# A change to a kernel

A Trainium2 kernel in raw Bass. Each change is traced through the code before it is run; then its result is given, and at the end why.

## The inputs

From the reference program:

~~~python
D_MODEL = 1024
BATCH = 1
SEQ = 512
DEPTH = 1
N_HEADS = 8
HEAD_DIM = 64
ATTN_WIDTH = N_HEADS * HEAD_DIM
MOBA_BLOCK = 256
MOBA_TOPK = 3
Q_CHUNK = 128
POOL_WINDOWS = (2, 4, 8, 16)
N_POOL_GROUPS = len(POOL_WINDOWS)
POOL_WIDTH = D_MODEL // 2
POOL_GROUP_IN = POOL_WIDTH // N_POOL_GROUPS
POOL_GROUP_OUT = D_MODEL // N_POOL_GROUPS
N_BRANCHES = 2
IN_PROJ_WIDTH = 3 * ATTN_WIDTH + POOL_WIDTH + N_BRANCHES * D_MODEL
N_EXPERT_GROUPS = 4
EXPERTS_PER_GROUP = 8
N_EXPERTS = N_EXPERT_GROUPS * EXPERTS_PER_GROUP
TOP_K_INNER = 2
EXPERT_HIDDEN = 256
N_ADA = 6
EPS = 1e-6
kernel_name = "hybrid_moba_pool_hiermoe_adaln"
_drawn_inputs = setup_inputs
def setup_inputs(seed: int = 0) -> dict:
    key = jax.random.key(seed)
    ks = jax.random.split(key, 24)
    f32 = jnp.float32
    L, D = DEPTH, D_MODEL
    def nrm(k, shape, s):
        return jax.random.normal(k, shape, f32) * s
    return {
        "x": nrm(ks[0], (BATCH, SEQ, D), 1.0),
        "c": nrm(ks[1], (BATCH, D), 1.0),
        "w_ada": nrm(ks[2], (L, D, N_ADA * D), 0.5 * D ** -0.5),
        "b_ada": nrm(ks[3], (L, N_ADA * D), 0.01),
        "norm1": 1.0 + nrm(ks[4], (L, D), 0.05),
        "w_in": nrm(ks[5], (L, D, IN_PROJ_WIDTH), D ** -0.5),
        "q_norm": 1.0 + nrm(ks[6], (L, HEAD_DIM), 0.05),
        "k_norm": 1.0 + nrm(ks[7], (L, HEAD_DIM), 0.05),
        "w_attn_up": nrm(ks[8], (L, ATTN_WIDTH, D), ATTN_WIDTH ** -0.5),
        "w_pool": nrm(ks[9], (L, N_POOL_GROUPS, POOL_GROUP_IN, POOL_GROUP_OUT), POOL_GROUP_IN ** -0.5),
        "pool_scale": 1.0 + nrm(ks[10], (L, D), 0.1),
        "w_out": nrm(ks[11], (L, D, D), D ** -0.5),
        "norm2": 1.0 + nrm(ks[12], (L, D), 0.05),
        "w_router_g": nrm(ks[13], (L, D, N_EXPERT_GROUPS), D ** -0.5),
        "b_router_g": nrm(ks[14], (L, N_EXPERT_GROUPS), 0.01),
        "w_router_e": nrm(ks[15], (L, D, N_EXPERTS), D ** -0.5),
        "b_router_e": nrm(ks[16], (L, N_EXPERTS), 0.01),
        "w1": nrm(ks[17], (L, N_EXPERT_GROUPS, EXPERTS_PER_GROUP, D, EXPERT_HIDDEN), D ** -0.5),
        "w3": nrm(ks[18], (L, N_EXPERT_GROUPS, EXPERTS_PER_GROUP, D, EXPERT_HIDDEN), D ** -0.5),
        "w2": nrm(ks[19], (L, N_EXPERT_GROUPS, EXPERTS_PER_GROUP, EXPERT_HIDDEN, D), EXPERT_HIDDEN ** -0.5),
    }
def setup_inputs(seed=0):
    import zlib
    import numpy as np
    out = dict(_drawn_inputs(seed))
    spreads = {}
    factors = {'b_ada': 4.5,
     'norm1': 5.324,
     'q_norm': 8.0,
     'k_norm': 8.0,
     'pool_scale': 3.319,
     'norm2': 3.939,
     'b_router_g': 8.0,
     'b_router_e': 8.0}
    for name, (base, spread) in spreads.items():
        noise = np.random.default_rng([zlib.crc32(name.encode()), seed]).standard_normal(out[name].shape)
        drawn = base * np.exp(spread * noise) if base else spread * noise
        out[name] = __import__('jax').numpy.asarray(drawn.astype(out[name].dtype))
    for name, factor in factors.items():
        out[name] = (out[name] * factor).astype(out[name].dtype)
    return out
~~~

## The kernel

This version passes the check below. Parts that the changes do not touch are left out, as marked.

~~~python
from contextlib import ExitStack
import concourse.bass as bass
from concourse import mybir
F32 = mybir.dt.float32
F32R = mybir.dt.float32r
BF16 = mybir.dt.bfloat16
I32 = mybir.dt.int32
ALU = mybir.AluOpType
ACT = mybir.ActivationFunctionType
AX = mybir.AxisListType
P = 128
T, D = 512, 1024
TT, KT = T // P, D // P
# ... lines 14 to 16 left out
PW = D // 2
WINDOWS = (2, 4, 8, 16)
NG, EPG = 4, 8
E = NG * EPG
F = 256
FT = F // P
SLOTS = 64
PAIRS = E // 2
MAXB = 2 * T // SLOTS
EPS = 1e-6
# ... lines 27 to 34 stand in the diff
def hybrid_trunk(nc, x, c, w_ada, b_ada, norm1, w_in, q_norm, k_norm, w_attn_up, w_pool, pool_scale, w_out,
                 norm2, w_router_g, b_router_g, w_router_e, b_router_e, w1, w3, w2, out):
# ... lines 37 to 46 left out
    xn2_d = nc.dram_tensor("xn2_scratch", (T, D), F32).ap()
    y_d = nc.dram_tensor("y_scratch", (2 * T, D), F32).ap()
    y2_d = nc.dram_tensor("y_overflow", (2 * T, D), F32).ap()
    ctx = ExitStack()
    with ctx:
        def sb(name, shape, dt=F32):
            return ctx.enter_context(nc.sbuf_tensor(name, shape, dt))
        def sem(name):
            return ctx.enter_context(nc.semaphore(name))
        bank = ctx.enter_context(nc.psum_tensor("bank", [P, 8, CH], F32))
        xs = sb("xs", [P, TT, D])
        hT_at = nc.sbuf_base
        hT = sb("hT", [P, KT, T])
# ... lines 60 to 62 left out
        g2b = sb("g2b", [P, D])
# ... lines 64 to 69 left out
        ident = sb("ident", [P, P])
        ones = sb("ones", [P, P])
# ... lines 72 to 90 left out
        gidx = sb("gidx", [P, PAIRS], I32)
# ... lines 92 to 115 left out
        def carve(base, start, *shape):
            n = 1
            for s in shape:
                n *= s
            v = base[:, start:start + n]
            names = "abcd"[:len(shape)]
            if len(shape) == 1:
                return v
            return v.rearrange(f"p ({' '.join(names)}) -> p {' '.join(names)}", **dict(zip(names[1:], shape[1:])))
# ... lines 125 to 128 left out
        slot = [carve(AR, 0, 4096), OU[:, 0:4096], OU[:, 4096:8192], carve(AR, 4096, 4096),
                carve(AR, 18432, 4096)]
        qT = carve(AR, 8192, HP, T)
        kT = carve(AR, 10240, HP, T)
        vt = carve(AR, 12288, TT, AW)
        pT = carve(AR, 14336, 4, T)
        attnT = carve(AR, 16384, HP, T)
        sg = carve(AR, 18432, KT, T)
        qn = carve(AR, 22528, 2, AW)
        PT = carve(AR, 22528, 2, 2, TT, P)
        pw = sg[:, 2:4, :].rearrange("p a (b n) -> p (a b) n", b=2)
        ptmp = [sg[:, 4, :], sg[:, 5, :]]
        rows = acc[:, 0, 0:CH]
# ... lines 142 to 144 left out
        h2T = probs[:, :, :, :].rearrange("p a b c -> p (a b c)").rearrange("p (u k t) -> p u k t", u=2, k=KT)
        IDX_GROUPS = [range(0, 2), range(2, PAIRS)]
# ... lines 147 to 154 stand in the diff
            e_ = 2 * len(qs)
            place.append([b[:, 0:e_ * SLOTS // 2].bitcast(BF16).rearrange("p (e s) -> p e s", e=e_) for b in starts])
        absb = carve(PR, 0, 2, CH)
        th = carve(g1b[:, :], 0, 2, FT, SLOTS)
        sl = carve(g1b[:, :], 256, 2, FT, SLOTS)
        hid = carve(g1b[:, :], 512, 2, FT, SLOTS)
# ... lines 161 to 165 left out
        w13 = [carve(r, 2048 if s == 1 else 0, 2, KT, F) for s, r in enumerate(ring)]
        w2s = [carve(r, 0 if s == 1 else 4096, FT, D) for s, r in enumerate(ring)]
# ... lines 168 to 174 stand in the diff
        cparts = sm[:, 36:60].bitcast(BF16).rearrange("p (t e c) -> p t e c", t=TT, c=3)
        RT = acc[:, :, :].rearrange("p a b -> p (a b)")
        def worker(base, size):
            used = [0]
            def take(*shape):
# ... lines 180 to 184 left out
                return carve(base, used[0] - n, *shape)
            return take
        work = worker(RT, 2 * D)
        lg = work(TT, NG + E)
        geq, goh, gdif, gexp, gpen = (work(TT, NG) for _ in range(5))
        gbest, gscore, gsum, best1, best2, score1, edif = (work(TT) for _ in range(7))
        em, eq1, maskf, rm = (work(TT, E) for _ in range(4))
        maskm, oh2b = (work(TT * E // 2).bitcast(BF16).rearrange("p (t e) -> p t e", t=TT) for _ in range(2))
        tok1, tokg = (work(PAIRS) for _ in range(2))
        work = worker(route[:, :], ROUTE)
        oh1, oh2, rk = (work(TT, E) for _ in range(3))
        cnt = work(E)
        nx = [work(E) for _ in range(3)]
# ... lines 198 to 201 left out
        ysb = [carve(PR, 1024, D), carve(RT, 0, D), carve(RT, D, D)]
# ... lines 203 to 225 left out
        silu_ready = sem("silu_ready")
# ... lines 227 to 290 left out
        idx_psum = sem("idx_psum")
        idx_ready = sem("idx_ready")
# ... lines 293 to 299 stand in the diff
        ab_done = sem("ab_done")
        ab_drained = sem("ab_drained")
        st_done = sem("st_done")
        th_ready = sem("th_ready")
        hid_ready = sem("hid_ready")
        y_done = sem("y_done")
        y_drained = sem("y_drained")
        y_stored = [sem(f"y_stored{i}") for i in range(3)]
# ... lines 308 to 346 left out
        def overflow_count(eng):
            eng.wait_ge(xtab_ready, 1)
            return eng.value_load(xtab[0:1, MAXB:MAXB + 1], min_val=0, max_val=MAXB)
        def overflow_blocks(eng, n, body, before=None, after=None):
            with eng.If(n > 0):
                if before:
                    before()
                with eng.Fori(0, n) as b:
# ... lines 355 to 374 stand in the diff
                + [("A", m) for m in range(KT)])
        side_no = {k: n for n, k in enumerate(SIDE)}
# ... lines 377 to 382 left out
        def drained(eng, u):
            if u < U_V:
                eng.wait_ge(unit_drained_dve, u + 1)
            else:
                eng.wait_ge(unit_drained_act, u - U_V + 1)
        @block.sync
        def _(sp):
            sp.dma_start(cols[:, C_, :], c.rearrange("b (p k) -> (b p) k", k=KT)).then_inc(c_loaded, 16)
            for n, k in enumerate(CHUNKS):
# ... lines 392 to 394 left out
                if n >= 4:
# ... lines 396 to 407 left out
                    elif old in ADA_NOW:
# ... lines 409 to 413 left out
                if k[0] == "ada":
                    src = ada_v[:, 4 * k[2]:4 * k[2] + 4, D * k[1]:D * (k[1] + 1)]
                    dst = slot[SLOT[n]].rearrange("p (k n) -> p k n", k=4)
                elif k[0] == "in":
                    src = win_v[:, :, CH * k[1]:CH * (k[1] + 1)]
                    dst = slot[SLOT[n]].rearrange("p (k n) -> p k n", k=KT)
                elif k[0] == "up":
                    src = wup_v
                    dst = slot[SLOT[n]].rearrange("p (k n) -> p k n", k=HP)
                else:
                    src = wout_v[:, :, CH * k[1]:CH * (k[1] + 1)]
# ... lines 425 to 427 left out
            def load13(e, s):
                sp.dma_start(w13[s][:, 0].rearrange("p k f -> p (k f)"), w1_v[e]).then_inc(w13_loaded[s], 16)
# ... lines 430 to 443 stand in the diff
            load2(3, 3)
            sp.wait_ge(yo_done, TT)
            load13(1, 1)
            load13(4, 4)
            for t in range(TT):
                if t == TT - 1:
                    sp.wait_ge(yo_done, 2 * TT)
                    load2(1, 1)
                sp.wait_ge(xn2_ready, t + 1)
                sp.dma_start(xn2_d[P * t:P * (t + 1), :], xn2[:, t, :]).then_inc(xn2_stored[t], 16)
            load13(2, 2)
            load2(2, 2)
            load2(4, 4)
            load13(5, 5)
            sp.wait_ge(ab_done, 1)
            load13(RING, 0)
            sp.wait_ge(idx_psum, 2)
            load2(5, 5)
            sp.wait_ge(ab_done, 2)
            load13(RING + 1, 1)
# ... lines 464 to 472 stand in the diff
                                 (w3_v, w13[0][:, 1].rearrange("p k f -> p (k f)")),
# ... lines 474 to 481 left out
            def overflow_zeros():
                sp.wait_ge(x_zeros, 1)
                sp.dma_start(y2_d.rearrange("(p n) d -> p n d", p=P),
                             ysb[1].unsqueeze(1).broadcast_to([P, 2 * T // P, D])).then_inc(y2_zeroed, 16)
# ... lines 486 to 489 left out
            for i in range(3):
                sp.wait_ge(y_stored[i], 16 * len(range(i, STORED, 3)))
            rows_of(y_d, yg_loaded)
            n_over = overflow_count(sp)
            sp.wait_ge(y_done, PAIRS)
# ... lines 495 to 501 left out
        def _(pe):
            mm = nc.tensor.matmul
# ... lines 504 to 590 left out
            def side(*k):
# ... lines 592 to 616 left out
                else:
# ... lines 618 to 623 left out
                    for kk in range(HP):
                        last = mm(bank[:, b, :], wu[:, kk, P * m:P * (m + 1)], attnT[:, kk, :],
                                  start=kk == 0, stop=kk == HP - 1)
                last.then_inc(side_done, 1)
            def ada_rows(v, part_half):
# ... lines 629 to 631 left out
                for kk in range(4):
                    k = 4 * part_half + kk
                    for h in range(2):
                        r = 32 * (2 * v + h)
                        last = mm(bank[r:r + 1, 7, :], cols[:, C_, k:k + 1], w[:, kk, CH * h:CH * (h + 1)],
                                  start=k == 0, stop=k == KT - 1, tile_position=(0, r))
                last.then_inc(ada_rows_done, 1)
            def ada_columns(v):
                pe.wait_ge(ada_rows_out, 2 * v + 2)
                for h in range(2):
                    r = 32 * (2 * v + h)
                    for m in range(KT):
                        last = mm(bank[SLOTS * h:SLOTS * (h + 1), 6, 8 * v + m:8 * v + m + 1],
                                  rows[r:r + 1, m:CH:KT], ones[r:r + 1, 0:1], start=True, stop=True,
# ... lines 646 to 651 stand in the diff
            pe.wait_ge(consts_ready, 1)
# ... lines 653 to 655 left out
            ada_rows(1, 0)
# ... lines 657 to 662 stand in the diff
            for u in range(UNITS):
# ... lines 664 to 698 left out
            def h2_transposes(t):
# ... lines 700 to 703 left out
                for k in range(KT):
                    last = nc.tensor.transpose(bank[:, 2 + 2 * (t % 2) + k % 2, P * (k // 2):P * (k // 2 + 1)],
                                               xn2[:, t, k:D:KT], ident[:, :])
                last.then_inc(h2T_psum, 1)
            def router(t):
# ... lines 709 to 711 left out
                for k in range(KT):
                    mm(o, h2T[:, t % 2, k, :], wr[:, k, :], start=k == 0, stop=False)
                mm(o, ones[0:1, :], br[:, :], start=False, stop=True).then_inc(logits_ready, 1)
# ... lines 715 to 717 left out
            for t in range(TT):
                project(t, 1)
                if t >= 1:
# ... lines 721 to 729 stand in the diff
                    mm(bank[:, 7, 32 * t:32 * (t + 1)], onesb[:, :], maskm[:, s, :], start=s == 0, stop=False)
                mm(bank[:, 7, 32 * t:32 * (t + 1)], lowb[:, :], maskm[:, t, :], start=t == 0, stop=True)
# ... lines 732 to 740 stand in the diff
                            lhs = place[g][t][:, e:e + 2, :].rearrange("p e s -> p (e s)")
                            last = mm(idx_bank(g)[:, 4 * q + c:4 * q + c + 2], lhs, rhs[:, t, :],
                                      start=t == 0, stop=t == TT - 1)
                    if q >= STORED:
                        i = q - STORED
                        for t in range(TT):
                            e = 2 * (q - IDX_GROUPS[g][0])
                            lhs = place[g][t][:, e:e + 2, :].rearrange("p e s -> p (e s)")
# ... lines 749 to 797 stand in the diff
                        for x, s in enumerate(slots):
# ... lines 799 to 814 stand in the diff
                    last = mm(bank[:, n, :], spreadT[:, i, t, :], yHL[:, i, part, w],
                              start=i == 0 and part == 0, stop=i == LAST - 1 and part == 1)
                if i == LAST - 1:
# ... lines 818 to 831 stand in the diff
            for n in range(6, 8):
# ... lines 833 to 837 left out
            def overflow(b):
                pe.wait_ge(x_place, b + 1)
                for n in range(2 * TT):
                    mm(bank[0:SLOTS, 0, 0:2], xplace[:, n, :], tokc[:, n % TT, :],
                       start=n == 0, stop=n == 2 * TT - 1)
                for n in range(TT, 2 * TT):
                    last = mm(bank[0:SLOTS, 0, 2:3], xplace[:, n, :], onesb[:, 0:1],
# ... lines 845 to 847 left out
                for k in range(KT):
                    last = nc.tensor.transpose(bank[:, k // 4, P * (k % 4):P * (k % 4 + 1)],
                                               xg[:, 0, k:D:KT], ident[:, :])
                last.then_inc(x_rowsT, 1)
                pe.wait_ge(x_in, b + 1)
# ... lines 853 to 859 stand in the diff
                for w in range(2):
                    for ft in range(FT):
                        last = mm(bank[:, 4, SLOTS * (2 * w + ft):SLOTS * (2 * w + ft + 1)],
# ... lines 863 to 865 left out
                for ft in range(FT):
                    for h in range(2):
                        last = mm(bank[0:SLOTS, 6 + h, :], hid[:, 0, ft, :],
                                  w2s[0][:, ft, CH * h:CH * (h + 1)], start=ft == 0, stop=ft == FT - 1)
                last.then_inc(x_y, 1)
            overflow_blocks(pe, counts[0], overflow)
        @block.scalar
        def _(act):
            sc = nc.scalar
# ... lines 875 to 882 left out
            sc.activation(cth, cols[:, C_, :], ACT.Tanh, scale=0.5).then_inc(cact_ready, 1)
            for t in range(TT):
                act.wait_ge(x_loaded[t], 16)
                sc.activation(xn[:, t, :], xs[:, t, :], ACT.Square, accum_out=st[:, t:t + 1]).then_inc(x_sq, 1)
# ... lines 887 to 911 left out
            def weights_high(u):
# ... lines 913 to 918 left out
                sc.copy(wH[:, u % 2], unit_weights(u)).then_inc(wH_ready, 1)
            for u in range(UNITS):
# ... lines 921 to 923 left out
                if u in (1, U_V - 1):
# ... lines 925 to 929 left out
                    for k in range(KT):
# ... lines 931 to 934 left out
                        sc.copy(cH[:, k, :], w[:, k, :]).then_inc(cH_ready, 1)
                if u == 2:
                    act.wait_ge(hT_dve, 4)
                    act.wait_ge(ada_rows_done, 4)
                    for k in range(KT):
                        sc.copy(hH[:, k, :], hT[:, k, :]).then_inc(hH_ready, 1)
# ... lines 941 to 945 left out
                if u == 0:
                    act.dma_start(g1b[:, :], b_ada[0, 2 * D:3 * D].partition_broadcast(P)).then_inc(g_bias_loaded, 16)
                    act.dma_start(g2b[:, :], b_ada[0, 5 * D:6 * D].partition_broadcast(P)).then_inc(g_bias_loaded, 16)
                if u < U_V:
                    if u >= 1:
                        act.wait_ge(qk_var, u)
                    sc.activation(sqbuf, bank[:, u % 2, :], ACT.Square).then_inc(qk_sq, 1)
                elif u < U_P:
                    sc.copy(vt[:, u - U_V, :], bank[:, u % 2, :]).then_inc(unit_drained_act, 1)
                elif u < U_GP:
                    sc.copy(pT[:, u - U_P, :], bank[:, u % 2, :]).then_inc(unit_drained_act, 1)
                else:
# ... lines 958 to 961 left out
                    sc.activation(sg[:, to, :], bank[:, u % 2, :], ACT.Tanh, scale=0.5).then_inc(unit_drained_act, 1)
                if 0 <= a - 2 < STEPS:
                    attend_out(a - 2)
            def out_weights_high(h, ks):
# ... lines 966 to 968 left out
                for k in ks:
                    sc.copy(w_out_high(h, k), w[:, k, :]).then_inc(oH_ready, 1)
            def merged_high(m):
                act.wait_ge(side_drained, side_no[("A", m)] + 1)
                sc.copy(mH[:, m, :], mergedT[:, m, :]).then_inc(mH_ready, 1)
# ... lines 974 to 983 left out
            def square(t):
# ... lines 985 to 987 left out
                sc.activation(xn2[:, t, :], xs[:, t, :], ACT.Square,
                              accum_out=st[:, 8 + t:9 + t]).then_inc(x1_sq, 1)
            def modulate(t):
# ... lines 991 to 995 left out
                for k in range(1, KT, 2):
                    last = sc.activation(h2T[:, t % 2, k, :],
                                         bank[:, 3 + 2 * (t % 2), P * (k // 2):P * (k // 2 + 1)], ACT.Identity,
# ... lines 999 to 1005 left out
            act.wait_ge(exp_in, 1)
# ... lines 1007 to 1032 stand in the diff
                w = slice(CH * h, CH * (h + 1))
                act.wait_ge(*((y_drained, STORED + 1) if i == 0 else (y_last, h + 1)))
                sc.copy(yHL[:, i, 0, w], ysb[(STORED + i) % 3][:, w]).then_inc(yH_ready, 1)
            counts = []
            def near_end():
                counts.append(overflow_count(act))
# ... lines 1039 to 1046 stand in the diff
                act.wait_ge(x_ab, b + 1)
                sc.copy(absb[:, 0, :], bank[:, 2, :]).then_inc(x_ab_drained, 1)
                act.wait_ge(x_st, b + 1)
                sc.activation(th[:, 0].rearrange("p f s -> p (f s)"), bank[:, 4, 0:FT * SLOTS],
                              ACT.Tanh, scale=0.5).then_inc(x_th, 1)
            overflow_blocks(act, counts[0], overflow)
        @block.vector
        def _(dve):
            v = nc.vector
            count = [0]
            def link(ins):
                count[0] += 1
                ins.then_inc(chain, 1)
                dve.wait_ge(chain, count[0])
# ... lines 1061 to 1090 left out
            v.tensor_scalar(st[:, 4:8], st[:, 0:4], 1.0 / D, EPS, ALU.mult, ALU.add).then_inc(x_var, 1)
# ... lines 1092 to 1122 left out
            def qk_norm(u):
# ... lines 1124 to 1128 left out
                dve.wait_ge(chain, count[0])
# ... lines 1130 to 1325 left out
            def indices(g):
                a, b = IDX_GROUPS[g][0], IDX_GROUPS[g][-1] + 1
                dve.wait_ge(idx_psum, g + 1)
# ... lines 1329 to 1333 left out
                v.tensor_copy(gidx[:, a:b], tokg[:, a:b]).then_inc(idx_ready, 1)
# ... lines 1335 to 1353 left out
                        v.tensor_reduce(cws[r, i:i + 1], bank[r, 7, a:a + 3], AX.X, ALU.add)
                v.tensor_copy(toks, tokg[:, STORED:PAIRS])
# ... lines 1356 to 1392 stand in the diff
                dve.wait_ge(y_done, q + 1)
                dve.wait_ge(y_stored[q % 3], 16 * (q // 3))
                for h in range(2):
                    w = slice(CH * h, CH * (h + 1))
                    last = v.scalar_tensor_tensor(out=ysb[q % 3][:, w], in0=bank[:, 6 + h, :], scalar=cws[:, i:i + 1],
                                                  in1=g2b[:, w], op0=ALU.mult, op1=ALU.mult)
# ... lines 1399 to 1402 left out
            def y_low(i, h):
                w = slice(CH * h, CH * (h + 1))
                dve.wait_ge(yH_ready, 2 * i + h + 1)
                last = v.tensor_tensor(yHL[:, i, 1, w], ysb[(STORED + i) % 3][:, w], yHL[:, i, 0, w].bitcast(F32),
# ... lines 1407 to 1416 left out
            counts = []
            def near_end():
                counts.append(overflow_count(dve))
# ... lines 1420 to 1422 left out
                for i in range(LAST):
                    last = v.tensor_scalar(spreadT[:, i].rearrange("p t q -> p (t q)"), iota_t, toks[:, i:i + 1], None,
                                           ALU.is_equal)
# ... lines 1426 to 1439 stand in the diff
            dve.wait_ge(exp_out, 2)
            link(v.tensor_scalar(best1, edif, 1.0, None, ALU.add))
            link(v.reciprocal(best1, best1))
# ... lines 1443 to 1449 stand in the diff
            def overflow_counts():
                link(v.tensor_scalar(nx[0], cnt, float(SLOTS), None, ALU.is_gt))
                for m in range(2, T // SLOTS):
# ... lines 1453 to 1482 left out
                link(v.tensor_tensor(rk, rk, xem, ALU.add))
# ... lines 1484 to 1490 stand in the diff
            for h in range(2):
                y_low(1, h)
            for n in range(2 * TT):
                t, w = n % TT, slice(CH * (n // TT), CH * (n // TT + 1))
                dve.wait_ge(spread_done, n + 1)
                v.tensor_tensor(xs[:, t, w], bank[:, n, :], xs[:, t, w], ALU.add).then_inc(out_ready, 1)
            def overflow(b):
# ... lines 1498 to 1519 left out
                dve.wait_ge(x_steps, 6 * b + 6)
# ... lines 1521 to 1527 stand in the diff
                v.scalar_tensor_tensor(out=sl[:, 0].rearrange("p f s -> p (f s)"),
# ... lines 1529 to 1536 left out
                for h in range(2):
                    w = slice(CH * h, CH * (h + 1))
                    last = v.tensor_tensor(ysb[0][r, w], bank[r, 6 + h, :], g2b[r, w], ALU.mult)
                last.then_inc(x_y_drained, 1)
                dve.wait_ge(x_stored, 16 * b + 16)
            def overflow_zeros():
                v.memset(ysb[1], 0.0).then_inc(x_zeros, 1)
# ... lines 1544 to 1548 left out
            overflow_blocks(dve, counts[0], overflow, overflow_zeros, overflow_rows)
        @block.gpsimd
        def _(pool):
            g = nc.gpsimd
            count = [0]
            def link(ins):
                count[0] += 1
                ins.then_inc(pool_link, 1)
                pool.wait_ge(pool_link, count[0])
# ... lines 1558 to 1603 left out
            pool.dma_start(y_d.rearrange("(p n) (h d) -> p (n h) d", p=P, h=2),
                           route[:, 0:CH].unsqueeze(1).broadcast_to([P, 4 * T // P, CH])).then_inc(y_zeroed, 16)
# ... lines 1606 to 1623 left out
            def gather(dst, ix, done):
                pool.indirect_dma_start(out=dst, out_offset=None, in_=xn2_d,
                                        in_offset=bass.IndirectOffsetOnAxis(ap=ix, axis=0),
                                        bounds_check=T - 1, oob_is_err=False).then_inc(done, 16)
            def scatter(src, ix, done, table=y_d):
                pool.indirect_dma_start(out=table, out_offset=bass.IndirectOffsetOnAxis(ap=ix, axis=0), in_=src,
                                        in_offset=None, bounds_check=2 * T - 1, oob_is_err=False).then_inc(done, 16)
            for t in range(TT):
                pool.wait_ge(xn2_stored[t], 16)
            for q in range(STORED + 5):
                if q >= 5:
                    if q == 5:
                        pool.wait_ge(sidx_ready, len(IDX_GROUPS))
                        pool.wait_ge(y_zeroed, 16)
                    pool.wait_ge(y_drained, q - 4)
                    scatter(ysb[(q - 5) % 3], sidx[:, q - 5:q - 4], y_stored[(q - 5) % 3])
                if q < PAIRS:
# ... lines 1641 to 1649 stand in the diff
                           allow_small_or_imprecise_dtypes=True).then_inc(tok_iota, 1)
            def overflow(b):
                pool.wait_ge(x_idx, b + 1)
                pool.sem_inc(x_turns, 1)
                gather(xg[:, 0, :], gidxx[:, :], x_rows)
                pool.wait_ge(x_y_drained, b + 1)
                pool.sem_inc(x_turns, 1)
                scatter(ysb[0], sidxx[:, :], x_stored, y2_d)
# ... lines 1658 to 1663 left out
            overflow_blocks(pool, overflow_count(pool), overflow, overflow_zeros, overflow_rows)
_INS = ['x', 'c', 'w_ada', 'b_ada', 'norm1', 'w_in', 'q_norm', 'k_norm', 'w_attn_up', 'w_pool', 'pool_scale',
        'w_out', 'norm2', 'w_router_g', 'b_router_g', 'w_router_e', 'b_router_e', 'w1', 'w3', 'w2']
def kernel(**inputs):
# ... lines 1668 to 1673 left out
    for name in _INS:
        a = _np.ascontiguousarray(inputs[name])
        arrays[f"in_{name}_dram"] = a
        args.append(nc.dram_tensor(f"in_{name}_dram", a.shape, _mybir.dt.from_np(a.dtype), kind="ExternalInput").ap())
    args.append(nc.dram_tensor("out_0_dram", (1, T, D), F32, kind="ExternalOutput").ap())
# ... lines 1679 to 1681 left out
~~~

## The check

Each version is built for the chip and then run in the instruction-level simulator with its race detector on. The run must end, and the outputs must be finite and agree with the reference within bounds. A version can fail by a data race, a semaphore race, a deadlock, NaN or inf, wrong values, a read of memory that it has not written, or a refusal by the build. The simulator fills memory that was never written with NaN and refuses most reads of bytes that still belong to an earlier tile. The race detector takes semaphore waits and drains, with what follows from them, as order. Queue order serves between TensorE's matmuls and transposes, except in the row-tile case below; on another engine it does not order a compute instruction's write after an earlier compute instruction's read, whatever the distance. It also counts as data races, when nothing orders them, two engines on one PSUM bank and 32-partition quadrant, reads included; two matmuls from different row tiles of one tiling mode into one bank and quadrant; and two Pool instructions in which different Q7 cores both read or both write the same 16 partitions, the cores being counted from each operand's start partition. A wait on an engine's compute instruction covers its earlier compute instructions. Most reads of SBUF or PSUM bytes last written under another tensor's name are refused, padding included.

## Change 1, to the kernel above

~~~diff
--- before.py
+++ after.py
@@ -27,8 +27,6 @@
 NEG = -1e30
 CH = 512
 RING = 6
-HEAD = E % RING
-TURNS = E // RING
 OUT_OF_BOUNDS = 4096
 LAST = 2
 STORED = PAIRS - LAST
@@ -147,8 +145,8 @@
         idx_bank = lambda g: bank[:, (2, 7)[g], :]
         HT = hT[:, :, :].rearrange("p a b -> p (a b)")
         PR = probs[:, :, :, :].rearrange("p a b c -> p (a b c)")
-        xg = carve(HT, 0, 3, D)
-        xgT = carve(HT, 3072, KT, P)
+        xg = carve(HT, 0, 2, D)
+        xgT = [carve(HT, 3072, KT, P), carve(HT, 2048, KT, P)]
         place = []
         for qs, starts in zip(IDX_GROUPS, ([HT[:, 3072 + 128 * t:] for t in range(TT)],
                                            [PR[:, 1024:], HT[:, 2048:], late[:, 10240:], late[:, 11264:]])):
@@ -168,7 +166,7 @@
         yg = carve(AR, 12288, TT, 2, D)
         yHL = nc.alloc_sbuf_tensor_at("y_parts", [P, LAST, 2, D], F32R, offset=arena_at + 4 * 20480)
         spreadT = nc.alloc_sbuf_tensor_at("slot_to_token", [P, LAST, TT, P], F32R, offset=hT_at + 4 * 1024)
-        iota_t = HT[:, 2048:2048 + T]
+        iota_t = HT[:, 0:T]
         sm = ones[:, :]
         cws, toks = sm[:, 0:LAST], sm[:, LAST:2 * LAST]
         cwe, cwr = (sm[:, a:a + TT * 2 * LAST].rearrange("p (t e) -> p t e", t=TT) for a in (4, 20))
@@ -293,7 +291,7 @@
         iotas_ready = sem("iotas_ready")
         w13_loaded = [sem(f"w13_loaded{i}") for i in range(RING)]
         w2_loaded = [sem(f"w2_loaded{i}") for i in range(RING)]
-        xg_loaded = [sem(f"xg_loaded{i}") for i in range(3)]
+        xg_loaded = [sem(f"xg_loaded{i}") for i in range(2)]
         xt_ready = sem("xt_ready")
         xgT_ready = sem("xgT_ready")
         xgT_act = sem("xgT_act")
@@ -355,20 +353,14 @@
                     body(b)
                 if after:
                     after()
-        def all_experts(eng, step, before_last=None, near_end=None):
-            for n in range(HEAD + RING):
-                step(n, 0)
-            with eng.Fori(1, TURNS - 1) as turn:
-                for j in range(RING):
-                    step(HEAD + j, turn)
-            if before_last:
-                before_last()
-            for n in range(E - RING, E):
+        def all_experts(step, before_last=None, near_end=None):
+            for n in range(E):
+                if n == E - RING and before_last:
+                    before_last()
                 if n == E - 1 and near_end:
                     near_end()
-                step(n, 0)
-        def reached(n, turn, m):
-            return n >= m if isinstance(turn, int) else True
+                step(n)
+        ROWS_AT = {0: 1, 2: 2, **{n: (n + 3) // 2 for n in range(3, E - 4, 2)}}
         xplace = MG.bitcast(BF16)[:, 0:2 * TT * SLOTS].rearrange("p (n s) -> p n s", s=SLOTS)
         block = ctx.enter_context(nc.Block())
         SIDE = ([("g1", 0), ("g1", 1), ("cols",), ("g2", 0), ("g2", 1)] + [("B", m) for m in range(KT)]
@@ -430,14 +422,13 @@
                 sp.dma_start(w13[s][:, 1].rearrange("p k f -> p (k f)"), w3_v[e]).then_inc(w13_loaded[s], 16)
             def load2(e, s):
                 sp.dma_start(w2s[s].rearrange("p k n -> p (k n)"), w2_v[e]).then_inc(w2_loaded[s], 16)
-            def load_pair(n, turn):
-                e = n + turn * RING
+            def load_pair(e):
                 for j in range(2):
-                    sp.wait_ge(ab_done, e + (j + 1 - RING))
-                    load13(e + j, (n + j) % RING)
-                sp.wait_ge(y_done, turn * (RING // 2) + (n // 2 + 1 - RING // 2))
+                    sp.wait_ge(ab_done, e + j + 1 - RING)
+                    load13(e + j, (e + j) % RING)
+                sp.wait_ge(y_done, e // 2 + 1 - RING // 2)
                 for j in range(2):
-                    load2(e + j, (n + j) % RING)
+                    load2(e + j, (e + j) % RING)
             load13(0, 0)
             load2(0, 0)
             load13(3, 3)
@@ -464,9 +455,8 @@
             sp.wait_ge(y_done, 1)
             load2(RING, 0)
             load2(RING + 1, 1)
-            with sp.Fori(1, TURNS) as turn:
-                for j in range(0, RING, 2):
-                    load_pair(HEAD + j, turn)
+            for e in range(RING + 2, E, 2):
+                load_pair(e)
             def overflow(b):
                 e = sp.value_load(xtab[0:1, bass.ds(b, 1)], min_val=0, max_val=E - 1)
                 for src, dst in ((w1_v, w13[0][:, 0].rearrange("p k f -> p (k f)")),
@@ -646,6 +636,9 @@
                                   tile_position=(r, SLOTS * h))
                 if v == 1:
                     last.then_inc(ada_cols_done, 1)
+            def keep_warm(count, b, n=CH):
+                for _ in range(count):
+                    mm(bank[:, b, 0:n], ident[:, :], g2b[:, 0:n] if n > P else ones[:, 0:n], start=True, stop=True)
             pe.wait_ge(c_silu, 1)
             ada_rows(0, 0)
             ada_rows(0, 1)
@@ -657,6 +650,7 @@
             ada_columns(0)
             ada_rows(1, 1)
             ada_columns(1)
+            keep_warm(6, 7, P)
             pe.wait_ge(ab1_ready, 1)
             for t in range(TT):
                 x_transposes([6, 7], t)
@@ -721,9 +715,11 @@
                     h2_transposes(t - 1)
                 if t >= 2:
                     router(t - 2)
+            keep_warm(3, 7)
             h2_transposes(TT - 1)
             router(TT - 2)
             router(TT - 1)
+            keep_warm(6, 5)
             pe.wait_ge(mask_ready, 1)
             for t in range(TT):
                 for s in range(t):
@@ -732,9 +728,9 @@
             for s in range(TT):
                 last = mm(bank[:, 7, 128:160], onesb[:, :], maskm[:, s, :], start=s == 0, stop=s == TT - 1)
             last.then_inc(rank_ready, 1)
-            def slot_sums(g):
+            def slot_sums(g, pairs=None):
                 pe.wait_ge(place_ready, g + 1)
-                for q in IDX_GROUPS[g]:
+                for q in pairs or IDX_GROUPS[g]:
                     for c, rhs in ((0, tokc[:, :, :]), (2, oh2b[:, :, 2 * q:2 * q + 2])):
                         for t in range(TT):
                             e = 2 * (q - IDX_GROUPS[g][0])
@@ -749,49 +745,52 @@
                             last = mm(idx_bank(g)[:, 64 + 6 * i:64 + 6 * i + 6], lhs,
                                       cparts[:, t, 2 * i:2 * i + 2, :].rearrange("p e c -> p (e c)"),
                                       start=t == 0, stop=t == TT - 1)
-                last.then_inc(idx_psum, 1)
+                if q == IDX_GROUPS[g][-1]:
+                    last.then_inc(idx_psum, 1)
+            keep_warm(2, 5)
             slot_sums(0)
-            def gather_transposes(n, turn):
-                q = n + turn * (RING // 2)
-                pe.wait_ge(xg_loaded[n % 3], turn * 16 + 16 * (n // 3 + 1))
-                if reached(n, turn, 1):
+            keep_warm(7, 5)
+            def gather_transposes(q):
+                pe.wait_ge(xg_loaded[q % 2], 16 * (q // 2 + 1))
+                if q >= 1:
                     pe.wait_ge(xgT_ready, q)
                     pe.wait_ge(xgT_act, q)
                 for k in range(KT):
                     last = nc.tensor.transpose(bank[:, k // 4, P * (k % 4):P * (k % 4 + 1)],
-                                               xg[:, n % 3, k:D:KT], ident[:, :])
+                                               xg[:, q % 2, k:D:KT], ident[:, :])
                 last.then_inc(xt_ready, 1)
-            def gate_up(n, turn):
-                e, s = n + turn * RING, n % RING
-                pe.wait_ge(w13_loaded[s], turn * 32 + 32 * (n // RING + 1))
+            def gate_up(n):
+                s = n % RING
+                pe.wait_ge(w13_loaded[s], 32 * (n // RING + 1))
                 if n % 2 == 0:
-                    pe.wait_ge(xgT_ready, n // 2 + 1 + turn * (RING // 2))
-                    pe.wait_ge(xgT_act, n // 2 + 1 + turn * (RING // 2))
-                if reached(n, turn, 2):
-                    pe.wait_ge(ab_drained, e - 1)
+                    pe.wait_ge(xgT_ready, n // 2 + 1)
+                    pe.wait_ge(xgT_act, n // 2 + 1)
+                if n >= 2:
+                    pe.wait_ge(ab_drained, n - 1)
                 for k in range(KT):
                     r = slice(SLOTS * (k % 2), SLOTS * (k % 2 + 1))
                     last = mm(bank[r, 2 + n % 2, :].rearrange("p (w f) -> p w f", w=2),
-                              xgT[:, k, SLOTS * (n % 2):SLOTS * (n % 2 + 1)],
+                              xgT[n // 2 % 2][:, k, SLOTS * (n % 2):SLOTS * (n % 2 + 1)],
                               w13[s][:, :, k, :], start=k < 2, stop=k >= KT - 2)
+                    if n == 1 and k in (1, 3, 5):
+                        slot_sums(1, IDX_GROUPS[1][5 * (k // 2):5 * (k // 2) + 5])
                 last.then_inc(ab_done, 1)
-            def fold_halves(n, turn):
-                e = n + turn * RING
-                pe.wait_ge(ab_drained, e + 1)
-                if reached(n, turn, 2):
-                    pe.wait_ge(hid_ready, e - 1)
+            def fold_halves(n):
+                pe.wait_ge(ab_drained, n + 1)
+                if n >= 2:
+                    pe.wait_ge(hid_ready, n - 1)
                 for w in range(2):
                     for ft in range(FT):
                         last = mm(bank[:, 4 + n % 2, SLOTS * (2 * w + ft):SLOTS * (2 * w + ft + 1)],
                                   absb[:, n % 2, F * w + ft:F * (w + 1):FT], fold[:, :], start=True, stop=True)
                 last.then_inc(st_done, 1)
-            def down(n, turn):
-                q = n // 2 + turn * (RING // 2)
+            def down(n):
+                q = n // 2
                 slots = (n % RING, (n + 1) % RING)
-                pe.wait_ge(hid_ready, n + 2 + turn * RING)
+                pe.wait_ge(hid_ready, n + 2)
                 for s in slots:
-                    pe.wait_ge(w2_loaded[s], turn * 16 + 16 * (n // RING + 1))
-                if reached(n, turn, 2):
+                    pe.wait_ge(w2_loaded[s], 16 * (n // RING + 1))
+                if n >= 2:
                     pe.wait_ge(y_drained, q)
                 for ft in range(FT):
                     for h in range(2):
@@ -799,16 +798,14 @@
                             last = mm(bank[SLOTS * x:SLOTS * (x + 1), 6 + h, :], hid[:, x, ft, :],
                                       w2s[s][:, ft, CH * h:CH * (h + 1)], start=ft == 0, stop=ft == FT - 1)
                 last.then_inc(y_done, 1)
-            def step(n, turn):
-                if reached(n, turn, 1):
-                    fold_halves(n - 1, turn)
-                gate_up(n, turn)
-                if n % 2 == 0 and reached(n, turn, 2):
-                    down(n - 2, turn)
-                if n == 0:
-                    slot_sums(1)
-                if n % 2 and n < E - 1:
-                    gather_transposes((n + 1) // 2, turn)
+            def step(n):
+                if n >= 1:
+                    fold_halves(n - 1)
+                gate_up(n)
+                if n % 2 == 0 and n >= 2:
+                    down(n - 2)
+                if n in ROWS_AT:
+                    gather_transposes(ROWS_AT[n])
             def spread(q, n):
                 i, t, w = q - STORED, n % TT, slice(CH * (n // TT), CH * (n // TT + 1))
                 for part in range(2):
@@ -818,14 +815,15 @@
                     last.then_inc(spread_done, 1)
             counts = []
             pe.wait_ge(idx_ready, 1)
-            gather_transposes(0, 0)
-            all_experts(pe, step, near_end=lambda: counts.append(overflow_count(pe)))
-            fold_halves(E - 1, 0)
+            gather_transposes(0)
+            keep_warm(2, 5)
+            all_experts(step, near_end=lambda: counts.append(overflow_count(pe)))
+            fold_halves(E - 1)
             pe.wait_ge(spreadT_ready, 1)
             pe.wait_ge(yL_ready, 1)
             for n in range(4):
                 spread(STORED, n)
-            down(E - 2, 0)
+            down(E - 2)
             for n in range(4, 6):
                 spread(STORED, n)
             pe.wait_ge(y_last, 2)
@@ -853,7 +851,7 @@
                 pe.wait_ge(x_loaded_w, 48 * b + 48)
                 for k in range(KT):
                     r = slice(SLOTS * (k % 2), SLOTS * (k % 2 + 1))
-                    last = mm(bank[r, 2, :].rearrange("p (w f) -> p w f", w=2), xgT[:, k, 0:SLOTS],
+                    last = mm(bank[r, 2, :].rearrange("p (w f) -> p w f", w=2), xgT[0][:, k, 0:SLOTS],
                               w13[0][:, :, k, :], start=k < 2, stop=k >= KT - 2)
                 last.then_inc(x_ab, 1)
                 pe.wait_ge(x_ab_drained, b + 1)
@@ -1007,26 +1005,25 @@
             sc.activation(gexp, gdif, ACT.Exp).then_inc(exp_out, 1)
             act.wait_ge(exp_in, 2)
             sc.activation(edif, edif, ACT.Exp).then_inc(exp_out, 1)
-            def modulate_gathered(n, turn):
-                q = n + turn * (RING // 2)
+            def modulate_gathered(q):
                 act.wait_ge(xt_ready, q + 1)
-                if reached(n, turn, 1):
-                    act.wait_ge(ab_done, q * 2)
+                if q >= 2:
+                    act.wait_ge(ab_done, 2 * q - 2)
                 for k in range(KT // 2, KT):
-                    last = sc.activation(xgT[:, k, :], bank[:, 1, P * (k % 4):P * (k % 4 + 1)], ACT.Identity,
+                    last = sc.activation(xgT[q % 2][:, k, :], bank[:, 1, P * (k % 4):P * (k % 4 + 1)], ACT.Identity,
                                          bias=ab2[:, 1, k:k + 1], scale=ab2[:, 0, k:k + 1])
                 last.then_inc(xgT_act, 1)
-            def step(n, turn):
-                e, b = n + turn * RING, n % 2
-                act.wait_ge(ab_done, e + 1)
-                if reached(n, turn, 2):
-                    act.wait_ge(st_done, e - 1)
+            def step(n):
+                b = n % 2
+                act.wait_ge(ab_done, n + 1)
+                if n >= 2:
+                    act.wait_ge(st_done, n - 1)
                 sc.copy(absb[:, b, :], bank[:, 2 + b, :]).then_inc(ab_drained, 1)
-                if n % 2 and n < E - 1:
-                    modulate_gathered((n + 1) // 2, turn)
-                act.wait_ge(st_done, e + 1)
-                if reached(n, turn, 2):
-                    act.wait_ge(hid_ready, e - 1)
+                if n in ROWS_AT:
+                    modulate_gathered(ROWS_AT[n])
+                act.wait_ge(st_done, n + 1)
+                if n >= 2:
+                    act.wait_ge(hid_ready, n - 1)
                 sc.activation(th[:, b].rearrange("p f s -> p (f s)"), bank[:, 4 + b, 0:FT * SLOTS],
                               ACT.Tanh, scale=0.5).then_inc(th_ready, 1)
             def y_high(i, h):
@@ -1039,8 +1036,8 @@
                 for h in range(2):
                     y_high(0, h)
             act.wait_ge(yo_drained, 2 * TT)
-            modulate_gathered(0, 0)
-            all_experts(act, step, near_end=near_end)
+            modulate_gathered(0)
+            all_experts(step, near_end=near_end)
             for h in range(2):
                 y_high(1, h)
             def overflow(b):
@@ -1356,37 +1353,35 @@
             one_hot(0, range(TT))
             indices(0)
             one_hot(1, range(0, 2))
-            def modulate_gathered(n, turn):
-                q = n + turn * (RING // 2)
+            def modulate_gathered(q):
                 dve.wait_ge(xt_ready, q + 1)
-                if reached(n, turn, 1):
-                    dve.wait_ge(ab_done, q * 2)
+                if q >= 2:
+                    dve.wait_ge(ab_done, 2 * q - 2)
                 for k in range(KT // 2):
-                    last = v.tensor_scalar(xgT[:, k, :], bank[:, k // 4, P * (k % 4):P * (k % 4 + 1)],
+                    last = v.tensor_scalar(xgT[q % 2][:, k, :], bank[:, k // 4, P * (k % 4):P * (k % 4 + 1)],
                                            ab2[:, 0, k:k + 1], ab2[:, 1, k:k + 1], ALU.mult, ALU.add)
                 last.then_inc(xgT_ready, 1)
-            def hidden(n, turn):
-                e, b = n + turn * RING, n % 2
-                dve.wait_ge(th_ready, e + 1)
-                if reached(n, turn, 2):
-                    dve.wait_ge(y_done, n // 2 + turn * (RING // 2))
+            def hidden(n):
+                b = n % 2
+                dve.wait_ge(th_ready, n + 1)
+                if n >= 2:
+                    dve.wait_ge(y_done, n // 2)
                 v.scalar_tensor_tensor(out=sl[:, b].rearrange("p f s -> p (f s)"),
                                        in0=th[:, b].rearrange("p f s -> p (f s)"), scalar=1.0,
                                        in1=bank[:, 4 + b, 0:FT * SLOTS], op0=ALU.add,
                                        op1=ALU.mult).then_inc(silu_ready, 1)
-                dve.wait_ge(silu_ready, e + 1)
+                dve.wait_ge(silu_ready, n + 1)
                 v.scalar_tensor_tensor(out=hid[:, b].rearrange("p f s -> p (f s)"),
                                        in0=sl[:, b].rearrange("p f s -> p (f s)"), scalar=0.5,
                                        in1=bank[:, 4 + b, FT * SLOTS:2 * FT * SLOTS], op0=ALU.mult,
                                        op1=ALU.mult).then_inc(hid_ready, 1)
-            def drain_y(n, turn):
-                q = n + turn * (RING // 2)
+            def drain_y(q):
                 dve.wait_ge(y_done, q + 1)
-                if reached(n, turn, 3):
-                    dve.wait_ge(y_stored[n % 3], turn * 16 + 16 * (n // 3))
+                if q >= 3:
+                    dve.wait_ge(y_stored[q % 3], 16 * (q // 3))
                 for h in range(2):
                     w = slice(CH * h, CH * (h + 1))
-                    last = v.tensor_tensor(ysb[n % 3][:, w], bank[:, 6 + h, :], g2b[:, w], ALU.mult)
+                    last = v.tensor_tensor(ysb[q % 3][:, w], bank[:, 6 + h, :], g2b[:, w], ALU.mult)
                 last.then_inc(y_drained, 1)
             def drain_last(i):
                 q = STORED + i
@@ -1426,14 +1421,14 @@
                 last.then_inc(spreadT_ready, 1)
                 add_stored(0, yg_loaded)
                 add_stored(1, yg_loaded)
-            def step(n, turn):
-                if n == E - 2 and isinstance(turn, int) and turn == 0:
+            def step(n):
+                if n == E - 2:
                     drain_last(0)
-                elif n % 2 == 0 and reached(n, turn, 2):
-                    drain_y(n // 2 - 1, turn)
-                if n % 2 and n < E - 1:
-                    modulate_gathered((n + 1) // 2, turn)
-                hidden(n, turn)
+                elif n % 2 == 0 and n >= 2:
+                    drain_y(n // 2 - 1)
+                if n in ROWS_AT:
+                    modulate_gathered(ROWS_AT[n])
+                hidden(n)
             dve.wait_ge(exp_out, 1)
             link(v.tensor_reduce(gsum, gexp, AX.X, ALU.add))
             link(v.reciprocal(gsum, gsum))
@@ -1443,7 +1438,7 @@
             link(v.tensor_tensor(cw[:, 0, :], best1, gsum, ALU.mult))
             link(v.tensor_tensor(cw[:, 1, :], cw[:, 0, :], edif, ALU.mult))
             weights_of_last()
-            modulate_gathered(0, 0)
+            modulate_gathered(0)
             one_hot(1, range(2, TT))
             indices(1)
             weights_by_slot()
@@ -1484,7 +1479,7 @@
                 for j, oh in enumerate((oh1, oh2)):
                     link(v.tensor_tensor(xem, rk, oh, ALU.mult))
                     link(v.tensor_reduce(posf[:, j, :], xem, AX.X, ALU.add))
-            all_experts(dve, step, overflow_counts, near_end)
+            all_experts(step, overflow_counts, near_end)
             for t in range(2, TT):
                 add_stored(t, yg_loaded)
             drain_last(1)
@@ -1521,7 +1516,7 @@
                 v.tensor_copy(xv[r, 6:7], xv[r, 5:6]).then_inc(x_idx, 1)
                 dve.wait_ge(x_rowsT, b + 1)
                 for k in range(KT):
-                    last = v.tensor_scalar(xgT[:, k, 0:SLOTS], bank[:, k // 4, P * (k % 4):P * (k % 4) + SLOTS],
+                    last = v.tensor_scalar(xgT[0][:, k, 0:SLOTS], bank[:, k // 4, P * (k % 4):P * (k % 4) + SLOTS],
                                            ab2[:, 0, k:k + 1], ab2[:, 1, k:k + 1], ALU.mult, ALU.add)
                 last.then_inc(x_in, 1)
                 dve.wait_ge(x_th, b + 1)
@@ -1641,9 +1636,9 @@
                     for g_, qs in enumerate(IDX_GROUPS):
                         if q == qs[0]:
                             pool.wait_ge(idx_ready, g_ + 1)
-                    if q >= 3:
-                        pool.wait_ge(xt_ready, q - 2)
-                    gather(xg[:, q % 3, :], gidx[:, q:q + 1], xg_loaded[q % 3])
+                    if q >= 2:
+                        pool.wait_ge(xt_ready, q - 1)
+                    gather(xg[:, q % 2, :], gidx[:, q:q + 1], xg_loaded[q % 2])
                 if q == PAIRS - 1:
                     pool.wait_ge(xt_ready, PAIRS - 1)
                     g.iota(iota_t, pattern=[[1, T]], base=0, channel_multiplier=0,
~~~

### Trace

1. The hunks in order.
   - `HEAD` and `TURNS` go.
   - `xg` shrinks from 3 slots to 2 (HT floats 0..2047). `xgT` becomes a list: [0] at HT 3072..4095, [1] at HT 2048..3071.
   - `iota_t` moves to HT 0..511. `xg_loaded` drops to two semaphores.
   - `all_experts` is fully unrolled, `reached` goes, and `ROWS_AT` is new.
   - `load_pair` and the SP loop are unrolled.
   - `keep_warm` is new, with calls on bank 7 (P columns), bank 7 (512 columns) and bank 5 (four calls). It reads `ident`, `ones`, `g2b`.
   - `slot_sums` takes `pairs`, and `idx_psum` rises only after the group's last pair.
   - PE: `gather_transposes`, `gate_up`, `fold_halves`, `down`, `step` are rewritten. `slot_sums(1)` moves from step 0 into `gate_up(1)`.
   - ACT and DVE: `modulate_gathered` writes `xgT[q % 2]` and waits `ab_done` 2q-2 for q >= 2. The other step functions are rewritten without `turn`.
   - The overflow path uses `xgT[0]`. Pool gathers into `q % 2` behind `xt_ready` q-1.

2. `ROWS_AT`, with E = 32: 0→1, 2→2, then `range(3, 28, 2)` gives 3→3, 5→4, ..., 27→15. Pairs 1 to 15 each appear once and pair 0 is called before the loop. All three engines test the same table, so the sequence of `xt_ready`, `xgT_ready` and `xgT_act` agrees.

3. Is the double-buffered `xgT` protected against its own earlier reader? Pair q overwrites what pair q-2 used in gates 2q-4 and 2q-3, whose completion is `ab_done` 2q-2. At q = 2 that is 2, at q = 3 it is 4, at q = 15 it is 28. The wait matches the reader exactly.

4. Does anything else live in the bytes of `xgT[1]`? The place list for group 1 is `[PR[:, 1024:], HT[:, 2048:], late[:, 10240:], late[:, 11264:]]`. Group 1 is pairs 2..15, so `e_` = 28 and each piece is 28 * 64 / 2 = 896 floats. Thus `place[1][1]` is HT 2048..2943, inside `xgT[1]` (2048..3071). Formerly these bytes were shared with `xg` slot 2, whose first gather is q = 2. Pool holds that gather with `pool.wait_ge(idx_ready, g_ + 1)`, value 2. What holds the new writer needs following.

5. The writers of `place[1][1]` on DVE: `one_hot(1, range(0, 2))`, before `modulate_gathered(0)`. Its reader is PE `slot_sums(1, ...)`, now at k = 1, 3, 5 of `gate_up(1)`, with pairs 2..6, 7..11, 12..15. For t = 1 it reads `place[g][t][:, e:e + 2, :]`, e = 2(q-2).

6. The first trips on PE: `gather_transposes(0)`, two warm matmuls, then step 0: `gate_up(0)` and `gather_transposes(1)`, because `ROWS_AT[0]` is 1. The latter waits `xg_loaded[1]` >= 16, `xgT_ready` >= 1, `xgT_act` >= 1 and raises `xt_ready` to 2. Only afterwards comes step 1: `fold_halves(0)`, waiting `ab_drained` >= 1, then `gate_up(1)` with the slot sums.

7. DVE half of pair 1: `modulate_gathered(1)` stands in DVE step 0, after `indices(1)`, which executes `dve.wait_ge(idx_psum, g + 1)` = 2. That increment is on the last slot sum. DVE's write of HT 2048..2559 is therefore ordered after PE's reads.

8. ACT half of pair 1: ACT calls `modulate_gathered(0)` and enters step 0. It waits `ab_done` >= 1, copies bank 2 (`ab_drained` = 1), then runs `modulate_gathered(1)`. Its only wait there is `act.wait_ge(xt_ready, q + 1)` = 2; q >= 2 is false, so there is no `ab_done` wait. It writes k = 4..7 of `xgT[1]`, HT 2560..3071. No ACT line between these waits on `idx_psum` or `idx_ready`.

9. Overlap: 2560..2943. Float 2560 is 512 into the place piece, bf16 element 1024, e = 16, hence q = 10. Pairs 10 to 15 of token tile 1 are affected, read in the second and third chunks of `slot_sums(1)`.

10. Can some chain order the two anyway? Forward: ACT waits `xt_ready` 2, raised by PE before the reads, so it covers none of them. Backward: PE's waits before the reads are `ab_drained` >= 1 (on the copy in front of the modulation), `w13_loaded` and `place_ready` >= 2. The first wait on `xgT_act` >= 2 is in `gate_up(2)` or `gather_transposes(2)`, later. `place_ready` 2 comes from DVE, which has waited for nothing that ACT does after its pair-1 transposes in the printed lines. The body of `one_hot` is left out, but a wait there could order ACT first only by destroying the place data. Neither direction is ordered safely: ACT writes while PE may still read, which is a data race in SBUF. ACT is likely to be first, and then the token indices of pairs 10..15 come out corrupt.

11. Is there a deadlock that would come sooner? DVE in `indices(1)` needs `gate_up(1)`. That needs `ab_drained` 1 from ACT, weights in ring slot 1, and place from DVE, already issued before. PE's `gather_transposes(1)` needs `xgT_ready` 1, raised before DVE blocks. SP waits `ab_done` 1, then `idx_psum` 2, then `ab_done` 2; all are reachable, and `load13(1, 1)` is already issued. No cycle.

12. `load_pair` at e = 8: `ab_done` 3 and 4, `y_done` 2; at e = 30: 25, 26 and 13. Same meaning as before.

13. PSUM: slot sums of group 1 write bank 7 while `gate_up(1)` accumulates in bank 3, so `first_mm` clears do not cross banks. `down(0)` uses banks 6 and 7 only after `hid_ready` 2, behind DVE's `indices(1)` and `weights_by_slot()`.

14. `keep_warm`: the first call on bank 7 comes after `ada_rows_out` >= 4, so the row drains are done. The later bank 5 calls precede the first use of bank 5 by `fold_halves(1)`. The call on bank 7 before `h2_transposes(TT - 1)` depends on the router's bank, whose line is left out, so it stays open.

15. `iota_t` over `xg` slot 0: the last gather there is q = 14, and its transposes are finished at `xt_ready` 15, the value Pool waits for (`PAIRS - 1`). `spreadT` at HT 1024..2047 is slot 1, last read for q = 15; DVE has seen `xt_ready` 16 in step 27, before `near_end`. Both close.

16. Weighing: the one firm fault is ACT's write of HT 2560..2943 for pair 1 against PE's `slot_sums(1)` reads, unordered on every schedule, found near the start of the expert loop. Wrong indices and values would follow from it, later. The forecast is a data race reported by the detector.

Verdict before the run: it fails with a data race (chance of passing: 4 in 100).

### Result

The version failed with a data race.

~~~text
RaceCondition: Single-core race (core 0)
READ(hT) without proper synchronization with prior op WRITE(hT) which is Activation instruction #210, but this READ is only synchronized with Activation instructions through #209.
Prior Instruction I-3615 : ACT Activation wait:S[xt_ready]>=2 out=[dt.float32@hT_set+2560:[[4096, 128], [1, 128]]] in=[dt.float32@bank_set+512:[[4096, 128], [1, 128]], dt.float32@ab2_set+12:[[16, 128], [1, 1]], dt.float32@ab2_set+4:[[16, 128], [1, 1]], 0] func=ActivationFunctionType.Identity 
Current Instruction I-2155 :  PE Matmult out=[dt.float32@bank_set+3624:[[4096, 128], [1, 2]]] in=[dt.bfloat16@tokc_set+2:[[8, 128], [1, 2]], dt.bfloat16@hT_set+5120:[[8192, 128], [1, 128]]] start_tensor_calc=False stop_tensor_calc=False tile_size=(128, 128) tile_position=(0, 0) 
~~~

## Trying a fix

Steps 8 to 10 found it: Activation #210 (I-3615) writes `hT` float 2560, the k = 4 piece of `xgT[1]`, after `xt_ready` >= 2 alone; PE's I-2155 reads bf16 5120, the same bytes, as place data. ACT must wait for `idx_psum` 2 before pair 1.

~~~diff
--- before.py
+++ after.py
@@ -1008,4 +1008,6 @@
             def modulate_gathered(q):
                 act.wait_ge(xt_ready, q + 1)
+                if q == 1:
+                    act.wait_ge(idx_psum, len(IDX_GROUPS))
                 if q >= 2:
                     act.wait_ge(ab_done, 2 * q - 2)
~~~

`idx_psum` 2 rises on the last slot sum, so it covers every read of the place pieces. No cycle appears: ACT has already raised `ab_drained` to 1, and `gate_up(1)` needs no other result that ACT makes after the new wait. DVE already takes the same order through `indices(1)`. The risk is a second fault deeper in the unrolled loop or at its end, where `iota_t` and `spreadT` reuse gather slots; those waits close on paper. Chance of passing: 82 in 100.

The patched version passed the check.

The passing run confirms that waiting for `idx_psum` 2 closes the reported race and that nothing else in the change trips the check; the patched version was not run on a chip. It cures the fault. It gives up the overlap of ACT's pair-1 modulation, and its tanh for expert 0, with `gate_up(1)` up to the last slot sum. No other printed place needs mending, and no hunk was tested alone.

## Why change 1 failed

The rule, stated in the check and on the Trainium skill's architecture page, is that engines run in parallel and unsynchronised accesses to the same bytes are a hazard. Before the change `xgT` stood at 3072, clear of the place piece, and the gather into slot 2 waited for `idx_ready` 2. A chip is exposed as well: ACT's floats can replace one-hot data before PE reads them, giving wrong indices (not run).

The trace in hindsight. The forecast was right, and by the real cause. Steps 8 to 10 decided it: ACT's wait for pair 1, the overlap, and the missing order both ways. Recounted, these hold: 896 floats, e = 16, q = 10, chunks 2..6, 7..11 and 12..15, and the `load_pair` values 3, 4, 2 and 25, 26, 13. Step 14 is incomplete: `h2_transposes(3)` also uses bank 5, and the waits before `keep_warm(6, 5)` are partly left out. Its open doubt on bank 7, and this one, are settled for the checker by the patched version, which keeps both calls. Step 10 rested in part on the unseen body of `one_hot`; the message confirms that nothing there orders the pair. Its list of PE's waits before the reads is not complete: `gather_transposes(1)` also waits for `xgT_act` >= 1, which covers ACT's work only up to pair 0 and orders nothing here.

To carry over. When a second buffer is laid over bytes that an earlier phase still reads, take each engine's first write into it and check that what the engine has waited for, directly or through another engine, covers the last old read, especially where a guard such as `if q >= 2` skips the first trips and the old read has moved later.
